# A change to a kernel

A Trainium2 kernel in raw Bass. Each change is traced through the code before it is run; then its result is given, and at the end why.

## The inputs

From the reference program:

~~~python
D_MODEL = 1024
BATCH = 1
SEQ = 256
DEPTH = 1
POOL_WINDOWS = (2, 4, 8, 16)
POOL_WIDTH = D_MODEL // 2
POOL_GROUP = POOL_WIDTH // len(POOL_WINDOWS)
HEAD_DIM = 64
N_HEADS = (D_MODEL // 2) // HEAD_DIM
N_KV_HEADS = 2
ATTN_WIDTH = N_HEADS * HEAD_DIM
KV_WIDTH = N_KV_HEADS * HEAD_DIM
WINDOW = 128
BLOCK = 128
ROPE_THETA = 500000.0
ROT_DIM = HEAD_DIM // 4
MIX_WIDTH = POOL_WIDTH + ATTN_WIDTH
IN_WIDTH = POOL_WIDTH + ATTN_WIDTH + 2 * KV_WIDTH
D_FF = 2816
EPS = 1e-6
NEG_INF = -1e30
CHUNK = 64
Q_BLOCK = 128
N_MEM = 256
SSD_HEADS = 16
SSD_HEAD_DIM = 64
SSD_D_INNER = SSD_HEADS * SSD_HEAD_DIM
SSD_GROUPS = 4
SSD_STATE = 128
SSD_CONV = 4
SSD_XBC = SSD_D_INNER + 2 * SSD_GROUPS * SSD_STATE
MLA_HEADS = 16
MLA_Q_RANK = 384
MLA_KV_RANK = 256
MLA_NOPE = 64
MLA_ROPE = 32
MLA_V = 64
ROPE_THETA_2 = 10000.0
MIX_WIDTH_2 = SSD_D_INNER + MLA_HEADS * MLA_V
IN_SSD = SSD_D_INNER + SSD_XBC + SSD_HEADS
IN_MLA = MLA_Q_RANK + MLA_KV_RANK + MLA_ROPE
MEM_HEADS = 4
def setup_inputs(seed=0):
    out = dict(first_inputs(seed))
    for name, value in second_inputs(seed + 1).items():
        if name != "x":
            out[name + "_2"] = value
    return out
def setup_inputs(seed=0):
    import zlib
    import numpy as np
    out = dict(_drawn_inputs(seed))
    spreads = {}
    factors = {'sinks': 5.391,
     'ffn2_post': 3.181,
     'norm_mix_w_2': 4.384,
     'ssd_conv_b_2': 8.0,
     'ssd_norm_w_2': 6.729,
     'mla_q_norm_w_2': 8.0,
     'mla_kv_norm_w_2': 8.0,
     'norm_memx_w_2': 8.0,
     'norm_mem_w_2': 8.0,
     'norm_ffn_w_2': 6.183,
     'ffn_conv_b_2': 26.319,
     'norm_final_w_2': 22.069,
     'ssd_d_2': 24.293}
    for name, (base, spread) in spreads.items():
        noise = np.random.default_rng([zlib.crc32(name.encode()), seed]).standard_normal(out[name].shape)
        drawn = base * np.exp(spread * noise) if base else spread * noise
        out[name] = __import__('jax').numpy.asarray(drawn.astype(out[name].dtype))
    for name, factor in factors.items():
        out[name] = (out[name] * factor).astype(out[name].dtype)
    return out
~~~

## The kernel

This version passes the check below. Parts that the changes do not touch are left out, as marked.

~~~python
from contextlib import ExitStack
import numpy as np
import concourse.bass as bass
from concourse import mybir
F32 = mybir.dt.float32
F32R = mybir.dt.float32r
BF16 = mybir.dt.bfloat16
I32 = mybir.dt.int32
ACT = mybir.ActivationFunctionType
ALU = mybir.AluOpType
AX = mybir.AxisListType
P = 128
TT = 2
S = TT * P
D = 1024
KT = D // P
DFF = 2816
EPS = 1e-6
NEG = -1e30
POOL_WINDOWS = (2, 4, 8, 16)
PW = 512
HEADS, HD = 8, 64
THETA1, ROT1 = 500000.0, 16
SH, SP_, SG, SN = 16, 64, 4, 128
THETA2, ROT2 = 10000.0, 32
MH, NOPE, ROPE, MV = 16, 64, 32, 64
QK = NOPE + ROPE
QR, KVR = 384, 256
IN2 = 3760
XBC0, TAIL0 = 1024, 3072
TAILW = IN2 - TAIL0
T_DT, T_Q, T_KV, T_KR = 0, 16, 16 + QR, 16 + QR + KVR
MEMH, MEMD = 4, 256
FC = 256
NCH = DFF // FC
RING = 3
UW = 2048
LAYERS = [("f0", 3 * NCH), ("win", 5), ("wout", 4), ("f1", 3 * NCH), ("in2", 15), ("out_ssd", 4),
# ... lines 39 to 44 left out
UNITS = _n
NORMS = [("f0", (1024,)), ("win", (1024,)), ("wout", (512, 512)), ("f1", (1024,)), ("in2", (1024,)),
         ("out_ssd", (256,) * 4), ("mla", (QR, KVR)), ("out_mla", None), ("mk", (1024,)),
         ("mq", (1024,)), ("mo", None), ("f2", (1024,))]
NIDX = {n: i for i, (n, _) in enumerate(NORMS)}
SCALE_FIRST = ("wout", "out_ssd", "mk", "mq")
GROUPS = [("swa", g, (1, 2), 4, HD) for g in range(2)] + [("mla", g, (1, 2), 4, MV) for g in range(4)] \
# ... lines 52 to 60 left out
ROW_TILES = [_at[0], _at[1], 128, 48]
COL_AT = [0, ROW_TILES[0], ROW_TILES[0] + ROW_TILES[1], ROW_TILES[0] + ROW_TILES[1] + 128]
NCOLS = COL_AT[3] + 48
COL_F0 = NCOLS
FCONV = COL_AT[2]
GAIN = {"f0": "ffn1_pre", "win": "mix_pre", "wout": "g_pool", "f1": "ffn2_pre", "in2": "norm_mix_w_2",
        "out_ssd": "ssd_norm_w_2", "mla": "mla_q_norm_w_2", "mk": "norm_mem_w_2", "mq": "norm_memx_w_2",
        "f2": "norm_ffn_w_2"}
def col(name):
    if name == "ffn1_pre":
        return COL_F0
    t, r, _ = ROWS[name]
    return COL_AT[t] + r
C_ID, C_TRI, C_GT, C_BAND, C_MASK, C_FREQ = 0, 128, 256, 384, 384 + 4 * 384, 384 + 4 * 384 + 256
NFREQ = ROT1 // 2 + ROT2 // 2
C_N = C_FREQ + NFREQ
# ... lines 77 to 91 left out
    f1 = THETA1 ** (-np.arange(0, ROT1, 2) / ROT1)
    f2 = 1.0 / (THETA2 ** (np.arange(0, ROT2, 2) / ROT2))
# ... lines 94 to 100 left out
def two_blocks(nc, a, consts, mla_rows, out):
    with ExitStack() as ctx:
        def sb(name, shape, dt=F32):
            return ctx.enter_context(nc.sbuf_tensor(name, shape, dt))
        def sem(name):
            return ctx.enter_context(nc.semaphore(name))
# ... lines 107 to 109 left out
        X = sb("X", [P, TT, D])
# ... lines 111 to 119 left out
        cols = sb("cols", [P, NCOLS + KT])
        rows_f0 = sb("rows_f0", [KT, P])
# ... lines 122 to 130 left out
        NA = TT * NFREQ
# ... lines 132 to 147 left out
        def view(at, *dims):
            v = arena[:, at:at + int(np.prod(dims))]
            if len(dims) == 2:
                return v.rearrange("p (a b) -> p a b", a=dims[0])
            if len(dims) == 3:
                return v.rearrange("p (a b c) -> p a b c", a=dims[0], b=dims[1])
            return v
# ... lines 155 to 191 left out
        PROB = {"swa": (9728, 12800, 1536), "mla": (0, 3072, 1536), "mem": (12288, 14336, 1024)}
        def prob(gi):
            at, _, n = PROB[GROUPS[gi][0]]
            return view(at + gi % 2 * n, n)
        def prob_T(gi):
            _, at, n = PROB[GROUPS[gi][0]]
            return view(at + gi % 2 * n, n)
        ps = ctx.enter_context(nc.psum_tensor("ps", [P, 8, 512], F32))
        dn = ps[:, 4:8, :].rearrange("p (t h) n -> p t (h n)", t=TT)
        def banks(b, n):
            return ps[:, b:b + n, :].rearrange("p b n -> p (b n)")
# ... lines 203 to 205 left out
        ident_n = lambda n: cst[0:n, C_ID:C_ID + n]
        def bc(ap, n):
            return ap.unsqueeze(ap.ndim).broadcast_to(list(ap.shape) + [n])
        def bh(ap, n):
            return ap.unsqueeze(1).broadcast_to([ap.shape[0], n] + list(ap.shape[1:]))
# ... lines 211 to 215 left out
        (cols_ps, cols_ready, consts_bf, half_ready) = map(sem, ("cols_ps", "cols_ready", "consts_bf", "half_ready"))
        (ang_ready, trig_ready) = map(sem, ("ang_ready", "trig_ready"))
        (ssq_done, rstd_done, scaled, xt_ps, xt_hi, xt_lo) = map(sem, (
            "ssq_done", "rstd_done", "scaled", "xt_ps", "xt_hi", "xt_lo"))
# ... lines 220 to 223 left out
        (post_ssq_done, post_rstd_done, post_t, x_ready) = map(sem, (
            "post_ssq_done", "post_rstd_done", "post_t", "x_ready"))
# ... lines 226 to 242 left out
        (act_step, dve_step, pool_step) = map(sem, ("act_step", "dve_step", "pool_step"))
        def kt_of(name):
            parts = dict(NORMS)[name]
            return -(-sum(parts) // P) if parts else KT
        def kts(name, k=0):
            i = NIDX[name]
            return sum(kt_of(n) for n, _ in NORMS[:i]) + k
        REAL = [n for n, p in NORMS if p]
        def parts_done(name):
            return sum(TT * len(dict(NORMS)[n]) for n in REAL[:REAL.index(name) + 1])
        END = {name: U0[name] + n for name, n in LAYERS}
        XU = ["f0", "wout", "f1", "out_ssd", "out_mla", "mo", "f2"]
        POST = ["f0", "wout", "f1", "final"]
        POST_SCALE = {"f0": 2.0, "wout": 1.0, "f1": 2.0, "final": 1.0}
        XS_OF = {"f0": 0, "win": 1, "f1": 2, "in2": 3, "mq": 5, "f2": 6}
        def width(u):
            if u == U0["in2"] + 10:
                return 8 * (IN2 - 3584)
            if U0["qup"] <= u < U0["kvup"]:
                return 3 * 512
            return UW
        mem_parts = {"f0": [X], "win": [X], "f1": [X], "in2": [X], "mq": [X], "f2": [X], "mk": [mem_x],
                     "wout": [pool_y, o1], "out_ssd": [y_ssd[:, :, g * 256:(g + 1) * 256] for g in range(4)],
                     "mla": [tail[:, :, T_Q:T_Q + QR], tail[:, :, T_KV:T_KV + KVR]]}
        IN2_CHUNKS = [2, 3, 4, 5, 6, 7, 0, 1]
        def in2_unit0(n):
            return U0["in2"] + (2 * n if n <= 5 else 2 * n - 1)
        block = ctx.enter_context(nc.Block())
        @block.sync
        def _(sp):
            def load(k, dst_src, c=0):
                if not isinstance(c, int) or k + 3 * c >= RING:
                    sp.wait_ge(resid, 3 * c + (k - RING + 1))
                for dst, src in dst_src:
                    sp.dma_start(dst, src).then_inc(weights_in[k % RING], 16)
            def rows_by_cols(k, w, row_tile, nk, c0, n):
                src = w.rearrange("(k p) n -> p k n", p=P)
                dst = raw[k % RING][:, 0:nk * n].rearrange("p (k n) -> p k n", k=nk)
                h = (nk + 1) // 2
                return [(dst[:, 0:h], src[:, row_tile:row_tile + h, c0:c0 + n]),
                        (dst[:, h:nk], src[:, row_tile + h:row_tile + nk, c0:c0 + n])]
            def gate_up(k, w, half, c):
                src = w.rearrange("(k p) (g n) -> p k g n", p=P, g=2)
                dst = raw[k % RING][:, :].rearrange("p (k g n) -> p k g n", k=4, g=2)
                return [(dst[:, :, g], src[:, 4 * half:4 * half + 4, g, bass.ds(c * FC, FC)]) for g in range(2)]
            def down(k, w, c):
                src = w.rearrange("(c k p) n -> c k p n", k=2, p=P)
                dst = raw[k % RING][:, :].rearrange("p (k n) -> p k n", k=2)
                rows_ = w.rearrange("(c p) n -> p c n", p=P)
                return [(dst[:, j], rows_[:, bass.ds(2 * c + j, 1), :].rearrange("p c n -> p (c n)")) for j in range(2)]
            def feed_forward(name, gu, dw):
                u = U0[name]
                load(u, gate_up(u, gu, 0, 0))
                load(u + 1, gate_up(u + 1, gu, 1, 0))
                load(u + 2, gate_up(u + 2, gu, 0, 1))
                load(u + 3, gate_up(u + 3, gu, 1, 1))
                load(u + 4, down(u + 4, dw, 0))
                with sp.Fori(0, NCH - 2) as j:
                    load(u + 5, gate_up(u + 5, gu, 0, j + 2), j)
                    load(u + 6, gate_up(u + 6, gu, 1, j + 2), j)
                    load(u + 7, down(u + 7, dw, j + 1), j)
                k = u + 3 * NCH - 1
                load(k, down(k, dw, NCH - 1))
            def two_row_tiles(name, w, first=0):
                for i in range(4):
                    k = U0[name] + i
                    load(k, rows_by_cols(k, w, first + 2 * i, 2, 0, D))
# ... lines 310 to 340 left out
            for t in range(TT):
                sp.wait_ge(x_ready, 2 * len(XU) + t + 1)
                sp.dma_start(out[0].rearrange("(t p) n -> p t n", p=P)[:, t, :], xs[:, t, :]).then_inc(out_written, 16)
            sp.wait_ge(out_written, 16 * TT)
        @block.scalar
        def _(act):
            steps_n = [0]
            def link(ins):
                steps_n[0] += 1
                ins.then_inc(act_step, 1)
                act.wait_ge(act_step, steps_n[0])
            act.dma_start(cst[:, 0:P], consts[:, 0:P]).then_inc(ident_in, 16)
            act.dma_start(rows_f0[:, :], a["ffn1_pre"][0].rearrange("(r n) -> r n", n=P)).then_inc(ident_in, 16)
            def split(k, c=0):
                if isinstance(c, int) and k + 3 * c >= UNITS:
                    return
                n = width(k) if isinstance(c, int) else UW
                act.wait_ge(weights_in[k % RING], 32 * c + 32 * (k // RING + 1))
                if not isinstance(c, int) or k + 3 * c >= RING:
                    act.wait_ge(unit_used, 3 * c + (k - RING + 1))
                act.activation(w_hi[k % RING][:, 0:n], raw[k % RING][:, 0:n], ACT.Copy).then_inc(rounded, 1)
            def norm(name):
                parts = dict(NORMS)[name]
                if parts:
                    if name in XS_OF and XS_OF[name]:
                        act.wait_ge(x_ready, 2 * XS_OF[name])
                    elif name == "f0":
                        for t in range(TT):
                            act.wait_ge(x_in[t], 16)
                    for i, src in enumerate(mem_parts[name]):
                        n, at = parts[i], sum(parts[:i])
                        for t in range(TT):
                            act.activation(xs[:, t, at:at + n], src[:, t, :], ACT.Square, scale=float(n) ** -0.5,
                                           accum_out=ssq[:, t, i:i + 1]).then_inc(ssq_done, 1)
                for k in range(kt_of(name)):
                    act.wait_ge(xt_ps, kts(name, min(k // 2 * 2 + 2, kt_of(name))))
                    src = ps[:, k // 2, k % 2 * S:k % 2 * S + S]
                    if parts:
                        g = col(GAIN[name]) + k
                        act.activation(xT_hi[:, k, :], src, ACT.Copy, scale=cols[:, g:g + 1]).then_inc(xt_hi, 1)
                    else:
                        act.activation(xT_hi[:, k, :], src, ACT.Copy).then_inc(xt_hi, 1)
            def post(name):
                i = POST.index(name)
                src = X if name == "final" else dn
                for t in range(TT):
                    if name == "final":
                        act.wait_ge(x_ready, 2 * len(XU) - 1 + t)
                    elif t == 0:
                        act.wait_ge(unit_used, END[name])
# ... lines 391 to 396 left out
            def rstd_is(name):
                act.wait_ge(rstd_done, REAL.index(name) + 1)
            def chunk(f, conv, k, c, peeled):
                j = c if peeled is None else 0
                fc = f * NCH + (peeled if peeled is not None else 2)
                split(k + 2, j)
                split(k + 3, j)
                for t in range(TT):
                    if t == 0:
                        act.wait_ge(gu_ps, j + (fc + 1))
                    else:
                        act.wait_ge(unit_used, 3 * j + (k + 2))
                    if conv:
                        act.activation(act_in[:, t, :], ps[:, t, :], ACT.Copy, scale=rstd[:, t, 0:1]).then_inc(u_ready, 1)
                    else:
                        act.activation(silu_g[:, t, :], ps[:, t, 0:FC], ACT.Silu, scale=rstd[:, t, 0:1]).then_inc(silu_done, 1)
                if peeled != 0:
                    split(k + 4, j)
                if conv:
                    n = fc - 2 * NCH
                    act.wait_ge(uT_ps, j + (n + 1))
                    act.wait_ge(taps_ready, j + (n + 1))
                    for q in range(4):
                        act.activation(conv_y[:, q, :], ps[:, 2 + q // 2, q % 2 * S:q % 2 * S + S], ACT.Identity,
                                       bias=conv_now[:, 6 + q // 2, q % 2:q % 2 + 1],
                                       scale=conv_now[:, 4 + q // 2, q % 2:q % 2 + 1]).then_inc(tap2, 1)
                    act.wait_ge(tap0, 4 * j + (4 * n + 4))
                    act.activation(silu_g[:, :, :], conv_y[:, 0:2, :], ACT.Silu).then_inc(conv_silu, 1)
                    act.wait_ge(conv_s, j + (n + 1))
                    act.activation(hT_hi[:, :, :], act_s[:, :, :], ACT.Copy).then_inc(hT_hi_done, 1)
                else:
                    act.wait_ge(hT_ps, j + (fc + 1))
                    act.activation(hT_hi[:, :, :].rearrange("p a b -> p (a b)"), ps[:, 2, :],
                                   ACT.Copy).then_inc(hT_hi_done, 1)
            def feed_forward(f, conv):
                name = f"f{f}"
                u = U0[name]
                if f == 0:
                    act.wait_ge(cols_ps, 1)
                    act.activation(cols[:, COL_F0:COL_F0 + KT], ps[:, 7, 0:KT], ACT.Copy).then_inc(cols_ready, 1)
                    act.wait_ge(cols_ready, 1)
                norm(name)
                if f == 0:
                    split(0)
                    split(1)
                rstd_is(name)
                chunk(f, conv, u, 0, 0)
                chunk(f, conv, u + 2, 0, 1)
                if f == 0:
                    act.wait_ge(cols_ps, 2)
                    act.activation(cols[:, 0:NCOLS], ps[:, 3, 0:NCOLS], ACT.Copy).then_inc(cols_ready, 1)
                    act.wait_ge(ang_ready, 1)
                    act.activation(trig[:, :, :, :], ang[:, :, :, :], ACT.Sin).then_inc(trig_ready, 1)
                    act.wait_ge(cols_ready, 2)
                with act.Fori(0, NCH - 3) as j:
                    chunk(f, conv, u + 5, j, None)
                chunk(f, conv, u + 3 * NCH - 4, 0, NCH - 1)
                split(u + 3 * NCH + 1)
            def dense(name, units):
                for i in range(units):
                    split(U0[name] + i + 2)
            def exps(gi):
# ... lines 459 to 464 left out
                for t in range(TT):
# ... lines 466 to 476 left out
                    else:
                        last.then_inc(p_ready, 1)
            def attention(first, n):
                exps(first)
                for gi in range(first + 1, first + n):
                    exps(gi)
# ... lines 483 to 486 left out
            for n in range(3):
                for i in range(2 if n < 2 else 1):
                    split(U0["win"] + 2 * n + i + 2)
                act.wait_ge(unit_used, min(U0["win"] + 2 * n + 2, END["win"]))
                w = 512 if n < 2 else 256
                act.activation(z1[:, 0, 512 * n:512 * n + w], ps[:, 2 * n, 0:w], ACT.Copy,
                               scale=rstd[:, 0, 0:1]).then_inc(z1_act, 1)
            act.wait_ge(dT_ps, 1)
            act.activation(dT[:, :, :].rearrange("p a b -> p (a b)"), banks(6, 2), ACT.Copy).then_inc(dT_ready, 1)
            act.wait_ge(qT1_ps, 1)
            act.activation(qT1[:, :, :].rearrange("p a b -> p (a b)"), banks(2, 2), ACT.Copy).then_inc(qT1_ready, 1)
            attention(0, 2)
            act.wait_ge(o_ready, 2)
# ... lines 500 to 507 left out
            for n, c in enumerate(IN2_CHUNKS):
                for i in range(1 if c == 7 else 2):
                    split(in2_unit0(n) + i + 2)
                act.wait_ge(unit_used, in2_unit0(n) + (1 if c == 7 else 2))
                b = n % 2 * 2
                if n < 4:
# ... lines 514 to 544 left out
            for t in range(TT):
                act.activation(xs_tok[:, t, :], dn[:, t, :], ACT.Copy).then_inc(xs_tok_ready, 1)
            act.wait_ge(cum_ps, 1)
            act.activation(sm[:, 8, :], ps[:, 3, 384:416], ACT.Exp).then_inc(cum_exp, 1)
# ... lines 549 to 560 left out
            for i in range(3):
                split(U0["qup"] + i + 2)
                act.wait_ge(unit_used, U0["qup"] + i + 1)
                act.activation(q_tok[:, 0, :, :].rearrange("p a b -> p (a b)")[:, 512 * i:512 * i + 512],
                               ps[:, 2 * i, :], ACT.Copy, scale=rstd[:, 0, 0:1]).then_inc(q2_act, 1)
            for s in range(4):
                if s % 2 == 0:
# ... lines 568 to 574 left out
                act.activation(v_tok[:, 0, 256 * s:256 * s + 256].rearrange("p (h n) -> p h n", h=4), kv[:, :, NOPE:],
                               ACT.Copy, scale=rstd[:, 0, 1:2]).then_inc(kv_act, 1)
            for j in range(0, 16, 2):
                act.wait_ge(mT_ps, j + 1)
                dst = qT2 if j < 8 else kT2
                act.activation(dst[0:QK, 2 * (j % 8):2 * (j % 8) + 2, :], ps[0:QK, j % 8, :].rearrange("p (a b) -> p a b", a=2),
                               ACT.Copy).then_inc(mT_act, 1)
            attention(2, 4)
            norm("out_mla")
# ... lines 584 to 587 left out
            act.wait_ge(unit_used, END["mk"])
            act.activation(m_tok[:, 0, :], dn[:, 0, :], ACT.Copy).then_inc(m_act, 1)
            act.wait_ge(m3_ps, 1)
            act.activation(kT3[:, 0:4, :].rearrange("p a b -> p (a b)"), banks(0, 2), ACT.Copy).then_inc(m3_act, 1)
            dense("mv", 4)
            act.wait_ge(unit_used, END["mv"])
            act.activation(v3[:, 0, :], dn[:, 0, :], ACT.Copy).then_inc(m_act, 1)
            norm("mq")
            dense("mq", 4)
            act.wait_ge(unit_used, END["mq"])
            act.activation(m_tok[:, 0, :], dn[:, 0, :], ACT.Copy).then_inc(m_act, 1)
            act.wait_ge(m3_ps, 2)
            act.activation(qT3[:, 0:4, :].rearrange("p a b -> p (a b)"), banks(0, 2), ACT.Copy).then_inc(m3_act, 1)
            attention(6, 2)
            norm("mo")
# ... lines 603 to 606 left out
        def _(pool):
            steps_n = [0]
            def link(ins):
                steps_n[0] += 1
                ins.then_inc(pool_step, 1)
                pool.wait_ge(pool_step, steps_n[0])
            def load_gain(i):
                name = ["ffn1_post", "mix_post", "ffn2_post", "norm_final_w_2"][i]
                src = a[name] if name == "norm_final_w_2" else a[name][0]
                pool.dma_start(gain_row[:, :], src.partition_broadcast(P)).then_inc(gain_in, 16)
            def norm(name):
                n = len(dict(NORMS)[name])
                pool.wait_ge(ssq_done, parts_done(name))
                link(nc.gpsimd.tensor_scalar(rstd[:, :, 0:n], ssq[:, :, 0:n], EPS, None, ALU.add))
                nc.gpsimd.tensor_tensor(rstd[:, :, 0:n], rstd[:, :, 0:n],
                                        neg_half[:, 0:TT * n].rearrange("p (t n) -> p t n", t=TT),
                                        ALU.pow).then_inc(rstd_done, 1)
            def post(name):
                i = POST.index(name)
                pool.wait_ge(post_ssq_done, 2 * i + 2)
                link(nc.gpsimd.tensor_scalar(post_rstd[:, :], post_ssq[:, :], EPS * POST_SCALE[name] ** 2, None, ALU.add))
                nc.gpsimd.tensor_tensor(post_rstd[:, :], post_rstd[:, :], neg_half[:, 0:TT],
                                        ALU.pow).then_inc(post_rstd_done, 1)
                if i < 3:
                    pool.wait_ge(x_ready, 2 * XU.index(name) + 2)
                    load_gain(i + 1)
            nc.gpsimd.memset(neg_half[:, :], -0.5).then_inc(half_ready, 1)
# ... lines 634 to 663 left out
            def step_rows(i):
                if i >= 4:
                    pool.wait_ge(dm_ps, i - 3)
                t, g = i // SG, i % SG
                nc.gpsimd.tensor_tensor(steps[:, 4 * g:4 * g + 4, :], bh(tri, 4), bc(adt[:, t, 4 * g:4 * g + 4], P),
                                        ALU.mult).then_inc(steps_ready, 1)
# ... lines 670 to 688 left out
            pool.dma_start(kT2[QK:QK + 2, :, :].rearrange("p a b -> p (a b)"), mla_rows[1]).then_inc(mask_rows_in, 16)
            pool.wait_ge(x_ready, 2 * XU.index("out_mla") + 2)
            for t in range(TT):
                pool.dma_start(mem_x[:, t, :], a["mem_2"][0].rearrange("(t p) n -> p t n", p=P)[:, t, :]).then_inc(mem_in, 16)
# ... lines 693 to 696 left out
            def taps(c, n):
                nc.gpsimd.tensor_copy(conv_now[:, :, :], fcols[:, :, bass.ds(n, 2)]).then_inc(taps_ready, 1)
# ... lines 699 to 704 left out
        def _(dve):
            steps_n = [0]
            def link(ins):
                steps_n[0] += 1
                ins.then_inc(dve_step, 1)
                dve.wait_ge(dve_step, steps_n[0])
            TTn = nc.vector.tensor_tensor
            STT = nc.vector.scalar_tensor_tensor
            def scale_rows(dst, src, factor):
                return nc.vector.tensor_scalar(dst, src, factor, None, ALU.mult)
            def split(k, c=0):
                if isinstance(c, int) and k + 3 * c >= UNITS:
                    return
                n = width(k) if isinstance(c, int) else UW
                dve.wait_ge(rounded, 3 * c + (k + 1))
                TTn(w_lo[k % RING][:, 0:n], raw[k % RING][:, 0:n], w_hi[k % RING][:, 0:n].bitcast(F32),
                    ALU.subtract).then_inc(resid, 1)
            def rstd_is(name):
                dve.wait_ge(rstd_done, REAL.index(name) + 1)
            def norm(name):
                parts = dict(NORMS)[name]
                if name in SCALE_FIRST:
                    rstd_is(name)
                    at = 0
                    for i, src in enumerate(mem_parts[name]):
                        for t in range(TT):
                            last = nc.vector.tensor_scalar(xs[:, t, at:at + parts[i]], src[:, t, :], rstd[:, t, i:i + 1],
                                                           None, ALU.mult)
                        at += parts[i]
                    last.then_inc(scaled, 1)
                for k in range(kt_of(name)):
                    dve.wait_ge(xt_hi, kts(name, min(k // 2 * 2 + 2, kt_of(name))))
                    src = ps[:, k // 2, k % 2 * S:k % 2 * S + S]
                    hi = xT_hi[:, k, :].bitcast(F32)
                    if parts:
                        g = col(GAIN[name]) + k
                        STT(out=xT_lo[:, k, :], in0=src, scalar=cols[:, g:g + 1], in1=hi, op0=ALU.mult,
                            op1=ALU.subtract).then_inc(xt_lo, 1)
                    else:
                        TTn(xT_lo[:, k, :], src, hi, ALU.subtract).then_inc(xt_lo, 1)
            def post(name):
                i = POST.index(name)
# ... lines 747 to 754 left out
                for t in range(TT):
                    STT(out=X[:, t, :], in0=xs[:, t, :], scalar=post_rstd[:, t:t + 1], in1=X[:, t, :], op0=ALU.mult,
                        op1=ALU.add).then_inc(x_ready, 1)
            def add_to_x(name):
                dve.wait_ge(unit_used, END[name])
                for t in range(TT):
                    TTn(X[:, t, :], dn[:, t, :], X[:, t, :], ALU.add).then_inc(x_ready, 1)
            def chunk(f, conv, k, c, peeled):
                j = c if peeled is None else 0
                fc = f * NCH + (peeled if peeled is not None else 2)
                split(k + 2, j)
                split(k + 3, j)
                if not conv:
                    for t in range(TT):
                        dve.wait_ge(silu_done, 2 * j + (2 * fc + t + 1))
                        STT(out=act_s[:, t, :], in0=ps[:, t, FC:2 * FC], scalar=rstd[:, t, 0:1], in1=silu_g[:, t, :],
                            op0=ALU.mult, op1=ALU.mult).then_inc(s_ready, 1)
                if peeled != 0:
                    split(k + 4, j)
                if conv:
                    n = fc - 2 * NCH
                    for tap, first_done in ((1, tap2), (0, tap1)):
                        back = 2 - tap
                        for q in range(4):
                            dve.wait_ge(first_done, 4 * j + (4 * n + (q // 2 * 2 + 1 if tap == 1 else q) + 1))
                            src = ps[:, 2 + q // 2, q % 2 * S:q % 2 * S + S]
                            STT(out=conv_y[:, q, back:S], in0=src[:, 0:S - back],
                                scalar=conv_now[:, 2 * tap + q // 2, q % 2:q % 2 + 1], in1=conv_y[:, q, back:S],
                                op0=ALU.mult, op1=ALU.add).then_inc(tap1 if tap == 1 else tap0, 1)
                    dve.wait_ge(conv_silu, j + (n + 1))
                    TTn(act_s[:, :, :], silu_g[:, :, :], conv_y[:, 2:4, :], ALU.mult).then_inc(conv_s, 1)
                    dve.wait_ge(hT_hi_done, j + (fc + 1))
                    TTn(hT_lo[:, :, :], act_s[:, :, :], hT_hi[:, :, :].bitcast(F32), ALU.subtract).then_inc(hT_lo_done, 1)
                else:
                    dve.wait_ge(hT_hi_done, j + (fc + 1))
                    TTn(hT_lo[:, :, :].rearrange("p a b -> p (a b)"), ps[:, 2, :],
                        hT_hi[:, :, :].rearrange("p a b -> p (a b)").bitcast(F32), ALU.subtract).then_inc(hT_lo_done, 1)
            n1 = ROT1 // 2
            def angles():
# ... lines 794 to 804 left out
                NA = TT * NFREQ
# ... lines 806 to 822 left out
            def feed_forward(f, conv):
                name = f"f{f}"
                u = U0[name]
                if f == 0:
                    dve.wait_ge(cols_ready, 1)
                norm(name)
                if f == 0:
                    split(0)
                    split(1)
                rstd_is(name)
                chunk(f, conv, u, 0, 0)
                if f == 0:
                    angles()
                chunk(f, conv, u + 2, 0, 1)
                if f == 0:
                    dve.wait_ge(cols_ready, 2)
                with dve.Fori(0, NCH - 3) as j:
                    chunk(f, conv, u + 5, j, None)
                chunk(f, conv, u + 3 * NCH - 4, 0, NCH - 1)
                split(u + 3 * NCH + 1)
            def dense(name, units):
                for i in range(units):
                    split(U0[name] + i + 2)
# ... lines 846 to 863 left out
            def prob_T_out(gi):
                kind, g, nk, hg, dv = GROUPS[gi]
                n = sum(nk) * hg * P
                dve.wait_ge(pT_ps, gi + 1)
                if gi >= 2:
                    dve.wait_ge(o_ps, gi - 1)
                nc.vector.tensor_copy(prob_T(gi)[:, 0:n], banks(3, 3)[:, 0:n]).then_inc(pT_ready, 1)
            def attn_out(gi):
# ... lines 872 to 884 left out
                last.then_inc(o_ready, 1)
            def attention(first, n):
                row_max(first)
                for gi in range(first, first + n):
                    if gi + 1 < first + n:
                        row_max(gi + 1)
                    prob_T_out(gi)
                    attn_out(gi)
            def rope(dst, src, half, sin, cos, tmp):
                (d1, d2), (s1, s2) = dst, src
                TTn(tmp[0], s1, cos, ALU.mult)
                TTn(tmp[1], s2, sin, ALU.mult)
                TTn(tmp[2], s2, cos, ALU.mult)
                link(TTn(tmp[3], s1, sin, ALU.mult))
                TTn(d1, tmp[0], tmp[1], ALU.subtract)
                return TTn(d2, tmp[2], tmp[3], ALU.add)
# ... lines 901 to 904 left out
            for n in range(3):
                for i in range(2 if n < 2 else 1):
                    split(U0["win"] + 2 * n + i + 2)
                dve.wait_ge(unit_used, min(U0["win"] + 2 * n + 2, END["win"]))
                w = 512 if n < 2 else 256
                scale_rows(z1[:, 1, 512 * n:512 * n + w], ps[:, 2 * n + 1, 0:w], rstd[:, 1, 0:1]).then_inc(z1_dve, 1)
# ... lines 911 to 940 left out
            for n, c in enumerate(IN2_CHUNKS):
# ... lines 942 to 944 left out
                if n <= 5:
                    dve.wait_ge(unit_used, in2_unit0(n) + (1 if c == 7 else 2))
                if n < 4:
                    if n >= 2:
# ... lines 949 to 1081 left out
            for t in range(TT):
                STT(out=xs[:, t, :], in0=X[:, t, :], scalar=post_rstd[:, t:t + 1], in1=gain_row[:, :],
                    op0=ALU.mult, op1=ALU.mult).then_inc(x_ready, 1)
        @block.tensor
        def _(pe):
            def product(out_, lhs, rhs, first, last):
                (lh, ll), (rh, rl) = lhs, rhs
                pe.matmul(out_, lh, rh, start=first, stop=False)
                pe.matmul(out_, lh, rl, start=False, stop=False)
                return pe.matmul(out_, ll, rh, start=False, stop=last)
            def xT(k, t):
                return xT_hi[:, k, t * P:t * P + P], xT_lo[:, k, t * P:t * P + P]
            def wt(k, at, n):
                return w_hi[k % RING][:, at:at + n], w_lo[k % RING][:, at:at + n]
            def norm(name):
                if name in SCALE_FIRST:
                    pe.wait_ge(scaled, SCALE_FIRST.index(name) + 1)
                src = {"out_mla": o2, "mo": o3, "mla": tail[:, :, T_Q:T_Q + QR + KVR]}.get(name, xs if name in SCALE_FIRST else X)
                for t in range(TT):
                    if name in XS_OF and src is X:
                        if XS_OF[name]:
                            pe.wait_ge(x_ready, 2 * XS_OF[name] - 1 + t)
                        else:
                            pe.wait_ge(x_in[t], 16)
                    for k in range(kt_of(name)):
                        ins = pe.transpose(ps[:, k // 2, k % 2 * S + t * P:k % 2 * S + t * P + P],
                                           src[:, t, k * P:k * P + P], ident)
                        if t == 1:
                            ins.then_inc(xt_ps, 1)
                pe.wait_ge(xt_lo, kts(name, kt_of(name)))
            def by_rows(name, i):
                k = U0[name] + i
                pe.wait_ge(resid, k + 1)
                for r in range(2):
                    for t in range(TT):
                        for h in range(2):
                            last = product(dn[:, t, 512 * h:512 * h + 512], xT(2 * i + r, t),
                                           wt(k, 1024 * r + 512 * h, 512), i == 0 and r == 0, i == 3 and r == 1)
                last.then_inc(unit_used, 1)
            def to_1024(name):
                for i in range(4):
                    by_rows(name, i)
            def chunk(k, b, n=512):
                for half in range(2):
                    pe.wait_ge(resid, k + half + 1)
                    for t in range(TT):
                        for r in range(4):
                            last = product(ps[:, b + t, 0:n], xT(4 * half + r, t), wt(k + half, n * r, n),
                                           half == 0 and r == 0, half == 1 and r == 3)
                    last.then_inc(unit_used, 1)
            def narrow(k, b, nk, at, n, stride, end=True):
                pe.wait_ge(resid, k + 1)
                for t in range(TT):
                    for r in range(nk):
                        last = product(ps[:, (b + t) % 8, 0:n], xT(r, t), wt(k, stride * r + at, n), r == 0, r == nk - 1)
                return last
            def gate_up(k, j):
                for half in range(2):
                    pe.wait_ge(resid, 3 * j + (k + half + 1))
                    for t in range(TT):
                        for r in range(4):
                            last = product(ps[:, t, :], xT(4 * half + r, t), wt(k + half, 512 * r, 512),
                                           half == 0 and r == 0, half == 1 and r == 3)
                        if half == 1 and t == 0:
                            last.then_inc(gu_ps, 1)
                    last.then_inc(unit_used, 1)
            def down(k, j, n_hT, first, final):
                pe.wait_ge(hT_lo_done, j + n_hT)
                pe.wait_ge(resid, 3 * j + (k + 1))
                for r in range(2):
                    for t in range(TT):
                        for h in range(2):
                            last = product(dn[:, t, 512 * h:512 * h + 512],
                                           (hT_hi[:, r, t * P:t * P + P], hT_lo[:, r, t * P:t * P + P]),
                                           wt(k, 1024 * r + 512 * h, 512), first and r == 0, final and r == 1)
                last.then_inc(unit_used, 1)
            def turn(f, conv, j, c):
                if conv:
                    for t in range(TT):
                        pe.wait_ge(u_ready, 2 * j + (2 * c + t + 1))
                        for q in range(4):
                            last = pe.transpose(ps[:, 2 + q // 2, q % 2 * S + t * P:q % 2 * S + t * P + P],
                                                act_in[:, t, q * P:q * P + P], ident)
                    last.then_inc(uT_ps, 1)
                else:
                    for t in range(TT):
                        pe.wait_ge(s_ready, 2 * j + (2 * (f * NCH + c) + t + 1))
                        for q in range(2):
                            last = pe.transpose(ps[:, 2, q * S + t * P:q * S + t * P + P],
                                                act_s[:, t, q * P:q * P + P], ident)
                    last.then_inc(hT_ps, 1)
            def small_columns():
                pe.wait_ge(rows_in, 16 * (len(ROWS) + 3))
                for i, n in enumerate(ROW_TILES):
                    last = pe.transpose(ps[:, 3, COL_AT[i]:COL_AT[i] + n], rows[0:n, i, :], ident_n(n))
                last.then_inc(cols_ps, 1)
            def feed_forward(f, conv):
                name = f"f{f}"
                u = U0[name]
                norm(name)
                gate_up(u, 0)
                turn(f, conv, 0, 0)
                gate_up(u + 2, 0)
                down(u + 4, 0, f * NCH + 1, True, False)
                turn(f, conv, 0, 1)
                if f == 0:
                    small_columns()
                with pe.Fori(0, NCH - 3) as j:
                    gate_up(u + 5, j)
                    down(u + 7, j, f * NCH + 2, False, False)
                    turn(f, conv, j, 2)
                gate_up(u + 3 * NCH - 4, 0)
                down(u + 3 * NCH - 2, 0, f * NCH + NCH - 1, False, False)
                turn(f, conv, 0, NCH - 1)
                down(u + 3 * NCH - 1, 0, f * NCH + NCH, False, True)
# ... lines 1197 to 1227 left out
            def turn_probs(gi):
                kind, g, nk, hg, dv = GROUPS[gi]
                pe.wait_ge(p_ready, 2 * gi + 2)
                if gi and GROUPS[gi - 1][0] == kind:
                    pe.wait_ge(pT_ready, gi)
                for i in range(sum(nk) * hg):
                    last = pe.transpose(banks(3, 3)[:, i * P:i * P + P], prob(gi)[:, i * P:i * P + P], ident)
                last.then_inc(pT_ps, 1)
            def weighted(gi):
                kind, g, nk, hg, dv = GROUPS[gi]
                pe.wait_ge(pT_ready, gi + 1)
                if gi and GROUPS[gi - 1][0] == kind:
                    pe.wait_ge(o_ready, gi)
                i = 0
                for t in range(TT):
                    for h in range(hg):
                        for kt in range(nk[t]):
                            if kind == "swa":
                                v = z1[:, kt, 1152 + HD * g:1152 + HD * g + HD]
                            elif kind == "mla":
                                v = v_tok[:, kt, (4 * g + h) * MV:(4 * g + h + 1) * MV]
                            else:
                                v = v3[:, kt, (hg * g + h) * MEMD:(hg * g + h + 1) * MEMD]
                            last = pe.matmul(ps[:, 6 + t, h * dv:h * dv + dv], prob_T(gi)[:, i * P:i * P + P], v,
                                             start=(kt == 0), stop=(kt == nk[t] - 1))
                            i += 1
                last.then_inc(o_ps, 1)
            def attention(first, n):
                scores(first)
                for gi in range(first, first + n):
                    if gi + 1 < first + n:
                        scores(gi + 1)
                    turn_probs(gi)
                    weighted(gi)
            pe.wait_ge(ident_in, 32)
            pe.transpose(ps[:, 7, 0:KT], rows_f0[:, :], ident_n(KT)).then_inc(cols_ps, 1)
            feed_forward(0, False)
            norm("win")
            u = U0["win"]
            chunk(u, 0)
            chunk(u + 2, 2)
            pe.wait_ge(x_ready, 2)
            narrow(u + 4, 4, 8, 0, 256, 256).then_inc(unit_used, 1)
            pe.wait_ge(z1_act, 1)
            pe.wait_ge(z1_dve, 1)
            for g in range(4):
                at = C_BAND + 384 * g
                out_ = ps[:, 6 + g // 2, g % 2 * S:g % 2 * S + S]
                pe.matmul(out_, z1[:, 0, g * P:g * P + P], cst[:, at:at + S], start=True, stop=True)
# ... lines 1277 to 1303 left out
            feed_forward(1, False)
            norm("in2")
            for n, c in enumerate(IN2_CHUNKS):
                if n >= 2:
                    pe.wait_ge(in2_act, n - 1)
                    pe.wait_ge(in2_dve, n - 1)
                if c == 7:
                    narrow(in2_unit0(n), n % 2 * 2, 8, 0, IN2 - 3584, IN2 - 3584).then_inc(unit_used, 1)
                else:
                    chunk(in2_unit0(n), n % 2 * 2)
                m = n - 1
                if 0 <= m < 4:
                    pe.wait_ge(in2_act, m + 1)
                    pe.wait_ge(in2_dve, m + 1)
                    if m < 2:
                        pe.wait_ge(x_ready, 6)
                    else:
                        pe.wait_ge(conv_tap, 12 * (m - 1))
                    for q in range(4):
# ... lines 1323 to 1341 left out
            def decay_sums(i):
                t, g = i // SG, i % SG
                pe.wait_ge(steps_ready, i + 1)
                if i < 2:
                    pe.wait_ge(cbm_ready, 4)
                else:
                    pe.wait_ge(dm_exp, i - 1)
                pe.matmul(ps[:, i % 2, :], later, steps[:, 4 * g:4 * g + 4, :].rearrange("p a b -> p (a b)"),
                          start=True, stop=True).then_inc(dm_ps, 1)
# ... lines 1351 to 1364 left out
                    pe.wait_ge(cum_exp, 1)
                    for g_ in range(SG):
                        last = pe.matmul(banks(2, 2)[:, g_ * 256:g_ * 256 + 256], cbm[:, g_, 2 * P:3 * P],
                                         xd_end[:, g_ * 256:g_ * 256 + 256], start=True, stop=True)
                    last.then_inc(off_ps, 1)
            norm("out_ssd")
            to_1024("out_ssd")
            norm("mla")
            pe.wait_ge(x_ready, 2 * XU.index("out_ssd") + 2)
            for i in range(3):
                narrow(U0["qup"] + i, 2 * i, 3, 0, 512, 512).then_inc(unit_used, 1)
            for s_ in range(4):
                k = U0["kvup"] + s_ // 2
                pe.wait_ge(resid, k + 1)
                if s_:
                    pe.wait_ge(q2_act, s_)
                    pe.wait_ge(q2_dve, s_)
                for t in range(TT):
                    for r in range(2):
# ... lines 1384 to 1406 left out
            def turn_m():
                for k in range(KT):
                    for t in range(TT):
                        last = pe.transpose(ps[:, k // 2, k % 2 * S + t * P:k % 2 * S + t * P + P],
                                            m_tok[:, t, k * P:k * P + P], ident)
                last.then_inc(m3_ps, 1)
            norm("mk")
            pe.wait_ge(x_ready, 2 * XU.index("out_mla") + 2)
            to_1024("mk")
            pe.wait_ge(m_act, 1)
# ... lines 1417 to 1435 left out
_NAMES = ["x", "positions", "ffn1_pre", "ffn1_w_gu", "ffn1_w_down", "ffn1_post", "mix_pre", "w_in", "w_pool",
# ... lines 1437 to 1442 left out
def kernel(**inputs):
# ... lines 1444 to 1447 left out
    for name in _NAMES:
        v = np.ascontiguousarray(inputs[name])
        arrays[f"in_{name}"] = v
        aps[name] = nc.dram_tensor(f"in_{name}", v.shape, mybir.dt.from_np(v.dtype), kind="ExternalInput").ap()
    fixed = []
    for name, v in zip(("shape_constants", "mla_mask_rows"), constants()):
        arrays[name] = v
        fixed.append(nc.dram_tensor(name, v.shape, F32, kind="ExternalInput").ap())
    out = nc.dram_tensor("out", (1, S, D), F32, kind="ExternalOutput").ap()
# ... lines 1457 to 1460 left out
~~~

## The check

Each version is built for the chip and then run in the instruction-level simulator with its race detector on. The run must end, and the outputs must be finite and agree with the reference within bounds. A version can fail by a data race, a semaphore race, a deadlock, NaN or inf, wrong values, a read of memory that it has not written, or a refusal by the build. The simulator fills memory that was never written with NaN and refuses most reads of bytes that still belong to an earlier tile. The race detector takes semaphore waits and drains, with what follows from them, as order. Queue order serves between TensorE's matmuls and transposes, except in the row-tile case below; on another engine it does not order a compute instruction's write after an earlier compute instruction's read, whatever the distance. It also counts as data races, when nothing orders them, two engines on one PSUM bank and 32-partition quadrant, reads included; two matmuls from different row tiles of one tiling mode into one bank and quadrant; and two Pool instructions in which different Q7 cores both read or both write the same 16 partitions, the cores being counted from each operand's start partition. A wait on an engine's compute instruction covers its earlier compute instructions. Most reads of SBUF or PSUM bytes last written under another tensor's name are refused, padding included.

## Change 1, to the kernel above

~~~diff
--- before.py
+++ after.py
@@ -251,6 +251,7 @@
         def parts_done(name):
             return sum(TT * len(dict(NORMS)[n]) for n in REAL[:REAL.index(name) + 1])
         END = {name: U0[name] + n for name, n in LAYERS}
+        TURN_BANK = {n: 4 if n in ("f0", "win", "f1", "in2", "f2") else 0 for n, _ in NORMS}
         XU = ["f0", "wout", "f1", "out_ssd", "out_mla", "mo", "f2"]
         POST = ["f0", "wout", "f1", "final"]
         POST_SCALE = {"f0": 2.0, "wout": 1.0, "f1": 2.0, "final": 1.0}
@@ -374,7 +375,7 @@
                                            accum_out=ssq[:, t, i:i + 1]).then_inc(ssq_done, 1)
                 for k in range(kt_of(name)):
                     act.wait_ge(xt_ps, kts(name, min(k // 2 * 2 + 2, kt_of(name))))
-                    src = ps[:, k // 2, k % 2 * S:k % 2 * S + S]
+                    src = ps[:, TURN_BANK[name] + k // 2, k % 2 * S:k % 2 * S + S]
                     if parts:
                         g = col(GAIN[name]) + k
                         act.activation(xT_hi[:, k, :], src, ACT.Copy, scale=cols[:, g:g + 1]).then_inc(xt_hi, 1)
@@ -433,7 +434,7 @@
                 u = U0[name]
                 if f == 0:
                     act.wait_ge(cols_ps, 1)
-                    act.activation(cols[:, COL_F0:COL_F0 + KT], ps[:, 7, 0:KT], ACT.Copy).then_inc(cols_ready, 1)
+                    act.activation(cols[:, COL_F0:COL_F0 + KT], ps[:, 3, 0:KT], ACT.Copy).then_inc(cols_ready, 1)
                     act.wait_ge(cols_ready, 1)
                 norm(name)
                 if f == 0:
@@ -734,7 +735,7 @@
                     last.then_inc(scaled, 1)
                 for k in range(kt_of(name)):
                     dve.wait_ge(xt_hi, kts(name, min(k // 2 * 2 + 2, kt_of(name))))
-                    src = ps[:, k // 2, k % 2 * S:k % 2 * S + S]
+                    src = ps[:, TURN_BANK[name] + k // 2, k % 2 * S:k % 2 * S + S]
                     hi = xT_hi[:, k, :].bitcast(F32)
                     if parts:
                         g = col(GAIN[name]) + k
@@ -1104,15 +1105,18 @@
                         else:
                             pe.wait_ge(x_in[t], 16)
                     for k in range(kt_of(name)):
-                        ins = pe.transpose(ps[:, k // 2, k % 2 * S + t * P:k % 2 * S + t * P + P],
+                        ins = pe.transpose(ps[:, TURN_BANK[name] + k // 2, k % 2 * S + t * P:k % 2 * S + t * P + P],
                                            src[:, t, k * P:k * P + P], ident)
                         if t == 1:
                             ins.then_inc(xt_ps, 1)
-                pe.wait_ge(xt_lo, kts(name, kt_of(name)))
+            def xT_there(name, k):
+                if name in NIDX:
+                    pe.wait_ge(xt_lo, kts(name, k + 1))
             def by_rows(name, i):
                 k = U0[name] + i
                 pe.wait_ge(resid, k + 1)
                 for r in range(2):
+                    xT_there(name, 2 * i + r)
                     for t in range(TT):
                         for h in range(2):
                             last = product(dn[:, t, 512 * h:512 * h + 512], xT(2 * i + r, t),
@@ -1121,11 +1125,13 @@
             def to_1024(name):
                 for i in range(4):
                     by_rows(name, i)
-            def chunk(k, b, n=512):
+            def chunk(k, b, n=512, first=None):
                 for half in range(2):
                     pe.wait_ge(resid, k + half + 1)
                     for t in range(TT):
                         for r in range(4):
+                            if t == 0:
+                                xT_there(first, 4 * half + r)
                             last = product(ps[:, b + t, 0:n], xT(4 * half + r, t), wt(k + half, n * r, n),
                                            half == 0 and r == 0, half == 1 and r == 3)
                     last.then_inc(unit_used, 1)
@@ -1135,11 +1141,13 @@
                     for r in range(nk):
                         last = product(ps[:, (b + t) % 8, 0:n], xT(r, t), wt(k, stride * r + at, n), r == 0, r == nk - 1)
                 return last
-            def gate_up(k, j):
+            def gate_up(k, j, first=None):
                 for half in range(2):
                     pe.wait_ge(resid, 3 * j + (k + half + 1))
                     for t in range(TT):
                         for r in range(4):
+                            if t == 0:
+                                xT_there(first, 4 * half + r)
                             last = product(ps[:, t, :], xT(4 * half + r, t), wt(k + half, 512 * r, 512),
                                            half == 0 and r == 0, half == 1 and r == 3)
                         if half == 1 and t == 0:
@@ -1179,7 +1187,7 @@
                 name = f"f{f}"
                 u = U0[name]
                 norm(name)
-                gate_up(u, 0)
+                gate_up(u, 0, name)
                 turn(f, conv, 0, 0)
                 gate_up(u + 2, 0)
                 down(u + 4, 0, f * NCH + 1, True, False)
@@ -1260,11 +1268,11 @@
                     turn_probs(gi)
                     weighted(gi)
             pe.wait_ge(ident_in, 32)
-            pe.transpose(ps[:, 7, 0:KT], rows_f0[:, :], ident_n(KT)).then_inc(cols_ps, 1)
+            pe.transpose(ps[:, 3, 0:KT], rows_f0[:, :], ident_n(KT)).then_inc(cols_ps, 1)
             feed_forward(0, False)
             norm("win")
             u = U0["win"]
-            chunk(u, 0)
+            chunk(u, 0, first="win")
             chunk(u + 2, 2)
             pe.wait_ge(x_ready, 2)
             narrow(u + 4, 4, 8, 0, 256, 256).then_inc(unit_used, 1)
@@ -1310,7 +1318,7 @@
                 if c == 7:
                     narrow(in2_unit0(n), n % 2 * 2, 8, 0, IN2 - 3584, IN2 - 3584).then_inc(unit_used, 1)
                 else:
-                    chunk(in2_unit0(n), n % 2 * 2)
+                    chunk(in2_unit0(n), n % 2 * 2, first=None if n else "in2")
                 m = n - 1
                 if 0 <= m < 4:
                     pe.wait_ge(in2_act, m + 1)
@@ -1371,6 +1379,7 @@
             to_1024("out_ssd")
             norm("mla")
             pe.wait_ge(x_ready, 2 * XU.index("out_ssd") + 2)
+            xT_there("mla", 4)
             for i in range(3):
                 narrow(U0["qup"] + i, 2 * i, 3, 0, 512, 512).then_inc(unit_used, 1)
             for s_ in range(4):
~~~

### Trace

1. The hunks, in the diff's order.
- `TURN_BANK` is new: 4 for f0, win, f1, in2 and f2, and 0 for every other norm.
- ACT `norm` reads `TURN_BANK[name] + k // 2`, so PSUM banks 4 to 7 for those five.
- ACT reads the ffn1_pre columns from bank 3 instead of bank 7.
- DVE `norm` gets the same bank move.
- PE `norm` transposes into the moved banks and loses its closing `xt_lo` wait. `xT_there(name, k)` waits `xt_lo` for one k, and `by_rows` calls it.
- `chunk` and `gate_up` take `first` and call `xT_there` at t == 0.
- `feed_forward` passes `name`. The first column transpose goes to bank 3.
- The win and in2 chunks pass their names, and `xT_there("mla", 4)` stands before the qup units.

2. Column move to bank 3. PE writes `ps[:, 3, 0:KT]` and increments `cols_ps`. ACT waits 1, then reads bank 3. The f0 norm fills banks 4 to 7, so its transposes do not meet that read. `small_columns` writes bank 3 later: PE has by then passed `gate_up`, which waited `xt_lo` up to 8, and every `xt_lo` follows an ACT `xt_hi` issued after the bank 3 read. That is ordered.

3. Is a product started before its xT slice exists? In `gate_up` at t = 0, half 0, r = 0 waits `xt_lo` at kts + 1; half 1, r = 3 waits kts + 8. For half 0, t = 1 reuses k = 0 to 3, already waited for. `by_rows` at i = 0 waits kts + 1 and + 2, and at i = 3 kts + 8. `xt_lo` follows `xt_hi` for the same k, so the hi half is covered too. For mla, k = 4 is the last of kt_of = 5, hence all five. "mv" is not in `NIDX`, but mk's products waited for all eight slices, which mv reuses. The slices are there.

4. Does an early product share a bank with the ACT and DVE reads still in progress? With base 4 the readers use banks 4 to 7, while `gate_up` and the first chunks of win and in2 write banks 0 and 1. With base 0 the readers use banks 0 to 3, while `by_rows` writes `dn`, banks 4 to 7. The later users of banks 4 to 7, such as `narrow(u + 4, 4, ...)` and `down`, come after all eight `xt_lo` waits. Inside a norm, ACT waits for both k of a bank and DVE for both `xt_hi` of it. These uses do not overlap.

5. The moved transposes now land in `dn`. Who still reads `dn` when they start? `dn = ps[:, 4:8, :]` viewed by t: t = 0 is banks 4 and 5, t = 1 is banks 6 and 7. A t = 0 pass of `norm` touches all four banks: k = 0 to 3 in banks 4 and 5, k = 4 to 7 in banks 6 and 7. Its only wait on X is `x_ready >= 2 * XS_OF[name] - 1`.

6. For win, f1 and in2 the prior residual update is `post`. Its printed final loop reads `xs` and X, not `dn`; the uses of `dn` come before it. `post_rstd` needs `post_ssq_done` at 2i + 2, both ACT squares. Part of `post` is left out, so the DVE read of `dn` is not shown; the printed loop gives no late read there. For f0 there is no earlier `dn` content, and PE waits only `x_in`.

7. For f2 the case differs. `XU` is f0, wout, f1, out_ssd, out_mla, mo, f2, with mo at index 5, and `POST` has no mo. Its update is therefore the other printed form, `add_to_x`: `TTn(X[:, t, :], dn[:, t, :], X[:, t, :], ALU.add).then_inc(x_ready, 1)`. Earlier entries give 10 increments. The t = 0 add reads banks 4 and 5 and brings `x_ready` to 11; the t = 1 add reads banks 6 and 7 and brings it to 12.

8. PE `norm("f2")`: `XS_OF["f2"]` is 6, so t = 0 waits `x_ready >= 11`. Then k = 0 to 3 write banks 4 and 5, which the finished add has released. k = 4 writes `ps[:, 6, 0:128]`, k = 5 bank 6 columns 256 to 383, and k = 6 and 7 bank 7. Only afterwards does t = 1 wait for 12. Hence the k = 4 to 7 transposes and the DVE read of `dn[:, 1, :]` in the same two banks, on all quadrants, have nothing between them. The same bytes are also overwritten, so wrong values could follow.

9. Could another printed wait supply 12? f2 is not in `SCALE_FIRST`, so there is no `scaled` wait. ACT's wait at 2 * 6 = 12 sits on ACT before its squares, and PE does not wait on those. `xT_there` comes after the transposes. `ident` gives no order with DVE. The PE lines just before `feed_forward(2, ...)` are left out; no hunk adds a wait there. With base 0 the t = 0 pass wrote banks 0 to 3, so waiting for 11 was sufficient then. The Trainium skill's PSUM page states that TensorE writing a bank and quadrant while VectorE reads it is a collision error, not an arbitrated stall.

10. Remaining places. The in2 norm sits behind `post("f1")`, as in step 6. xT overwrites by ACT still follow `xt_ps`, which PE issues after the older matmuls. No space or operand shape changes: k = 7 gives bank 7, columns up to 511.

11. Weighing: the pipelining waits and the column move hold. The f2 norm breaks the `dn` hand-over, since one half of the residual add releases banks that the other half is still reading. The race is expected at that point, ahead of any comparison of values; the residual doubt is an unseen PE wait after mo.

Verdict before the run: it fails with a data race (chance of passing: 8 in 100).

### Result

The version failed with a data race.

~~~text
PsumBankConflict: PSUM bank conflict (core 0): PE WRITE(ps) and the earlier DVE READ(ps) both use PSUM bank 6, partitions 0-31, and nothing orders them: the earlier instruction is DVE instruction #558 and engine PE is only synchronized with DVE instructions through #557.
Prior Instruction I-2463 : DVE TensorTensor out=[dt.float32@X_set+1024:[[2048, 128], [1, 1024]]] in=[dt.float32@ps_set+3072:[[4096, 128], [1, 1024]], dt.float32@X_set+1024:[[2048, 128], [1, 1024]]] op=AluOpType.add  update:S[x_ready]++1
Current Instruction I-5565 :  PE Matmult out=[dt.float32@ps_set+3072:[[4096, 128], [1, 128]]] in=[dt.float32@cst_set:[[2200, 128], [1, 128]], dt.float32@X_set+512:[[2048, 128], [1, 128]]] start_tensor_calc=True stop_tensor_calc=True is_transpose=True tile_size=(128, 128) tile_position=(0, 0) 
~~~

## Trying a fix

Steps 7 and 8 found this. DVE #558 is the t = 1 `add_to_x("mo")`: offset 3072 is bank 6, 1024 elements reach bank 7. PE's I-5565 is the t = 0, k = 4 transpose (`X_set+512`), ordered only through #557, the t = 0 add. PE needs `x_ready` 12 first.

~~~diff
--- before.py
+++ after.py
@@ -1102,5 +1102,5 @@
                     if name in XS_OF and src is X:
                         if XS_OF[name]:
-                            pe.wait_ge(x_ready, 2 * XS_OF[name] - 1 + t)
+                            pe.wait_ge(x_ready, 2 * XS_OF[name] - 1 + (1 if name == "f2" else t))
                         else:
                             pe.wait_ge(x_in[t], 16)
~~~

Both f2 passes now wait for 12, so the two adds out of `dn` end before any transpose into banks 4 to 7. The count is reachable: `add_to_x("mo")` needs only mo's products, queued earlier on PE. The win, f1 and in2 norms keep their staggered waits, and the run passed them before this fault. What remains is f2's feed-forward, not yet reached; its early products use banks 0 and 1, released by mo's `xt_lo` waits. Chance of passing: 90 in 100.

The patched version passed the check.

The pass confirms that `x_ready` 12 is reachable and closes the race in the simulator; the patched version was not run on a chip. It cures the fault with slightly more order than needed: f2's k = 0 to 3 transposes at t = 0, in banks 4 and 5, need only 11, so their overlap with the second add is given up. That mo's calls stand earlier rested on left-out lines.

## Why change 1 failed

The Trainium skill's PSUM page decides the case: a TensorE write and a VectorE read in one bank and 32-partition quadrant at the same time raise a hardware error and are not arbitrated or stalled, and the colliding read mostly returns wrong data. In the original kernel the wait for 11 was enough, because the t = 0 pass of f2 wrote banks 0 to 3, outside `dn`. A chip would be exposed too; not run there.

The trace in hindsight. Steps 7 to 9 decided it and hold. Step 6 rested on the left-out part of `post` for win, f1 and in2, and step 9 on left-out PE lines before `feed_forward(2, ...)`. The failure shows that no hidden PE wait supplied 12. The pass of the patched version, with the waits for win, f1 and in2 unchanged, supports step 6 and the per-slice `xt_lo` waits of steps 3 and 4 in the simulator.

To carry over. When a change moves an engine's access into a PSUM bank and 32-partition quadrant that another engine may still be using, recount the waits before the moved access against that engine's last read or write there, including half-by-half hand-overs such as `dn` by t.
